# A change to a kernel

A Trainium2 kernel in Tile for eight cores. Each change is traced through the code before it is run; then its result is given, and at the end why.

## The inputs

From the reference program:

~~~python
D_MODEL = 1024
BATCH = 1
SEQ = 1024
DEPTH = 1
DEC_BATCH = 1
DEC_SEQ = 256
PAST_LEN = 128
F32 = jnp.float32
HEAD_DIM = 64
MIX_WIDTH = D_MODEL
N_HEADS_A = MIX_WIDTH // (2 * HEAD_DIM)
WIDTH_A = N_HEADS_A * HEAD_DIM
N_HEADS_B = MIX_WIDTH // (2 * HEAD_DIM)
N_KV_B = N_HEADS_B // 4
WIDTH_B = N_HEADS_B * HEAD_DIM
KV_WIDTH_B = N_KV_B * HEAD_DIM
IN_COLS = 3 * WIDTH_A + WIDTH_B + 2 * KV_WIDTH_B
SPLITS = (WIDTH_A, 2 * WIDTH_A, 3 * WIDTH_A, 3 * WIDTH_A + WIDTH_B, 3 * WIDTH_A + WIDTH_B + KV_WIDTH_B)
DILATED_PATTERNS = ((128, 1), (512, 4), (2048, 16))
ROPE_THETA = 500000.0
ROPE_DIMS_A = HEAD_DIM // 4
AXIAL_THETA = 10000.0
GRID_W = 64
Q_BLOCK = 128
N_GROUPS = 4
EXPERTS_PER_GROUP = 8
N_EXPERTS = N_GROUPS * EXPERTS_PER_GROUP
TOP_K_IN_GROUP = 2
D_EXPERT = D_MODEL // 2
MOE_BLOCK = 128
EPS = 1e-6
NEG = -1e30
kernel_name = 'hybrid_dilated_axial_hmoe_encoder'
_drawn_inputs = setup_float32
def setup_float32(seed: int = 0) -> dict:
    key = jax.random.key(0)
    ks = jax.random.split(key, 26)
    D = D_MODEL
    nrm = jax.random.normal
    return {
        'x_prompt': nrm(ks[0], (BATCH, SEQ, D), F32),
        'x_sample': nrm(ks[1], (DEC_BATCH, DEC_SEQ, D), F32),
        'c_prompt': nrm(ks[2], (BATCH, D), F32),
        'c_sample': nrm(ks[3], (DEC_BATCH, D), F32),
        'ln1_g': 1.0 + 0.05 * nrm(ks[4], (DEPTH, D), F32),
        'ln2_g': 1.0 + 0.05 * nrm(ks[5], (DEPTH, D), F32),
        'w_ada': 0.5 * D ** -0.5 * nrm(ks[6], (DEPTH, D, 6 * D), F32),
        'b_ada': 0.02 * nrm(ks[7], (DEPTH, 6 * D), F32),
        'w_in': D ** -0.5 * nrm(ks[8], (DEPTH, D, IN_COLS), F32),
        'w_out': MIX_WIDTH ** -0.5 * nrm(ks[9], (DEPTH, MIX_WIDTH, D), F32),
        'qn_g': 1.0 + 0.05 * nrm(ks[10], (DEPTH, HEAD_DIM), F32),
        'kn_g': 1.0 + 0.05 * nrm(ks[11], (DEPTH, HEAD_DIM), F32),
        'on_a_g': 1.0 + 0.05 * nrm(ks[12], (DEPTH, WIDTH_A), F32),
        'on_b_g': 1.0 + 0.05 * nrm(ks[13], (DEPTH, WIDTH_B), F32),
        'w_rg': D ** -0.5 * nrm(ks[14], (DEPTH, D, N_GROUPS), F32),
        'b_rg': 0.01 * nrm(ks[15], (DEPTH, N_GROUPS), F32),
        'w_re': D ** -0.5 * nrm(ks[16], (DEPTH, D, N_EXPERTS), F32),
        'b_re': 0.01 * nrm(ks[17], (DEPTH, N_EXPERTS), F32),
        'w1': D ** -0.5 * nrm(ks[18], (DEPTH, N_EXPERTS, D, D_EXPERT), F32),
        'w3': D ** -0.5 * nrm(ks[19], (DEPTH, N_EXPERTS, D, D_EXPERT), F32),
        'w2': D_EXPERT ** -0.5 * nrm(ks[20], (DEPTH, N_EXPERTS, D_EXPERT, D), F32),
        'lnf_g': 1.0 + 0.05 * nrm(ks[21], (D,), F32),
        'w_adaf': 0.5 * D ** -0.5 * nrm(ks[22], (D, 2 * D), F32),
        'b_adaf': 0.02 * nrm(ks[23], (2 * D,), F32),
    }
def setup_float32(seed=0):
    import zlib
    import numpy as np
    out = dict(_drawn_inputs(seed))
    spreads = {}
    factors = {'ln1_g': 4.974,
     'ln2_g': 3.299,
     'qn_g': 8.0,
     'kn_g': 8.0,
     'on_a_g': 4.43,
     'on_b_g': 4.625,
     'b_rg': 37.895,
     'b_re': 8.0}
    for name, (base, spread) in spreads.items():
        noise = np.random.default_rng([zlib.crc32(name.encode()), seed]).standard_normal(out[name].shape)
        drawn = base * np.exp(spread * noise) if base else spread * noise
        out[name] = jnp.asarray(drawn.astype(out[name].dtype))
    for name, factor in factors.items():
        out[name] = (out[name] * factor).astype(out[name].dtype)
    return out
def setup_inputs():
    return {k: jnp.asarray(v).astype(jnp.bfloat16) for k, v in setup_float32(0).items()}
~~~

## The kernel

This version passes the check below. Parts that the changes do not touch are left out, as marked.

~~~python
import numpy as np
import concourse.bass as bass
from concourse import mybir
from concourse.kernels.custom_comms.mesh import (
    tile_mesh_allgather_device as mesh_ag,
    tile_mesh_alltoall_device as mesh_a2a,
)
from concourse.replica_groups import get_dma_mask_from_physical, logical_to_physical_core_id
from concourse.libnrt import PhysicalAddress
F32 = mybir.dt.float32
BF16 = mybir.dt.bfloat16
F16 = mybir.dt.float16
# ... lines 13 to 17 left out
ds = bass.ds
# ... lines 19 to 24 left out
def _tables():
# ... lines 26 to 34 left out
    cc, sc = tab(tok % 64, 32, f(10000.0))
    cb = np.concatenate([cr, cr, cc, cc], -1)
    sb = np.concatenate([-sr, sr, -sc, sc], -1)
    rope = np.concatenate([a.reshape(128, -1) for a in (ca, sa, cb, sb)], 1)
    d = p[:, None] - (np.arange(1920)[None] - 896)
    m = (abs(d) <= 64) * 1 + ((d % 4 == 0) & (abs(d) <= 256)) + ((d % 16 == 0) & (abs(d) <= 1024))
    mask = np.where(m > 0, np.log(np.maximum(m, 1)), -1e30).astype(f)
# ... lines 42 to 50 left out
    for i, q in enumerate((3, 4, 5, 1)):
# ... lines 52 to 55 left out
    misc = np.concatenate([ident, pad, tri, iota, tokid, sel, tsel.reshape(128, 320), fold, p[:, None] // 32 == np.arange(4), p[:, None] % 32 == np.arange(32)], 1).astype(f)
    return misc, rope, mask
def kernel(tc, ins, outs):
    nc = tc.nc
    misc_np, rope_np, mask_np = _tables()
    misc_d = nc.inline_tensor(misc_np, name="misc_tab")
    rope_d = nc.inline_tensor(rope_np, name="rope_tab")
    mask_d = nc.inline_tensor(mask_np, name="mask_tab")
    V, S, G, T = nc.vector, nc.scalar, nc.gpsimd, nc.tensor
    def rsqrt(out, in0, scale, eps):
        V.tensor_scalar(out=out, in0=in0, scalar1=scale, scalar2=eps, op0=ALU.mult, op1=ALU.add)
        S.activation(out=out, in_=out, func=ACT.Sqrt)
        V.reciprocal(out=out, in_=out)
    def newton(y, v, t, eng):
        V.tensor_scalar(out=y.bitcast(I32), in0=v.bitcast(I32), scalar1=1, scalar2=None, op0=ALU.logical_shift_right)
        V.tensor_scalar(out=y.bitcast(I32), in0=y.bitcast(I32), scalar1=-1.0, scalar2=1597463007.0, op0=ALU.mult, op1=ALU.add)
        for _ in range(3):
            if eng is V:
                V.scalar_tensor_tensor(out=t, in0=y, scalar=-0.5, in1=y, op0=ALU.mult, op1=ALU.mult)
                V.tensor_tensor(out=t, in0=t, in1=v, op=ALU.mult)
                V.scalar_tensor_tensor(out=y, in0=t, scalar=1.5, in1=y, op0=ALU.add, op1=ALU.mult)
            else:
                eng.tensor_tensor(out=t, in0=y, in1=y, op=ALU.mult)
                eng.tensor_tensor(out=t, in0=t, in1=v, op=ALU.mult)
                eng.tensor_scalar(out=t, in0=t, scalar1=-0.5, scalar2=1.5, op0=ALU.mult, op1=ALU.add)
                eng.tensor_tensor(out=y, in0=y, in1=t, op=ALU.mult)
    h2all = nc.dram_tensor("h2all", [1280, 1024], F16)
    pbuf = nc.dram_tensor("pbuf", [1408, 1024], BF16)
    from contextlib import ExitStack
    with ExitStack() as top:
        pp = top.enter_context(tc.tile_pool(name="pp", bufs=1))
        ps = top.enter_context(tc.psum_pool(name="ps", bufs=2))
        def ps_s():
            return ps.tile([128, 1024], F32, tag="s", name="ps_s")
        def ps_s3(shape, dt=F32):
            return ps.tile(shape, dt, tag="s", name="ps_s3")
        def ps_t(shape, dt):
            return ps.tile(shape, dt, tag="t", name="ps_t")
        def ps_o(shape, dt=F32):
            return ps.tile(shape, dt, tag="o", name="ps_o")
        qk_cm = tc.tile_pool(name="qk", bufs=1)
# ... lines 97 to 104 stand in the diff
        xT = p1.tile([128, 8, 1280], BF16, name="xT")
        xsrc = [ins["x_prompt"][0][i * 128 : (i + 1) * 128, :] for i in range(8)]
        xsrc += [ins["x_sample"][0][i * 128 : (i + 1) * 128, :] for i in range(2)]
# ... lines 108 to 116 stand in the diff
        def load_mod(q):
            src = w_ada if q < 6 else w_adaf
            base = (q if q < 6 else q - 6) * 1024
            nc.sync.dma_start(out=wa[:, :, q, :], in_=src[:, :, ds(pid * 128 + base, 128)])
# ... lines 121 to 143 stand in the diff
        iotaF = tabs[:, 128:256]
# ... lines 145 to 193 stand in the diff
        V.tensor_scalar_add(cf[:], cf[:], 1.0)
        V.reciprocal(out=cf[:], in_=cf[:])
        V.tensor_mul(cf[:], cf[:], ctv)
        cs4 = pp.tile([128, 8, 4], F16, name="cs4")
        cfv = cf[:].rearrange("p (s k) -> p k s", s=2)
        V.tensor_copy(out=cs4[:, :, 0:2], in_=cfv)
        V.tensor_sub(cs4[:, :, 2:4], cfv, cs4[:, :, 0:2])
        pv = ps_t([128, 24], BF16)
        T.transpose(pv[:], vrow[:], identB[0:24, 0:24])
        vec = pp.tile([128, 24], F32, name="vec")
        V.tensor_copy(out=vec[:], in_=pv[:])
        modc = pp.tile([128, 8, 8, 2], F32, name="modc")
        def do_mod(q0, q1):
            n = q1 - q0
            pm = ps_o([128, n, 4])
            for q in range(n):
                for kc in range(8):
                    T.matmul(pm[:, q, :], lhsT=wa[:, kc, q0 + q, :], rhs=cs4[:, kc, :], start=(kc == 0), stop=(kc == 7))
            ml = pp.tile([128, n, 2], F32, name=f"ml{q0}")
            V.tensor_tensor(out=ml[:], in0=pm[:, :, 0:2], in1=vec[:, q0:q1].unsqueeze(2).to_broadcast([128, n, 2]), op=ALU.add)
            V.tensor_tensor(out=ml[:], in0=pm[:, :, 2:4], in1=ml[:], op=ALU.add)
            pr = ps_o([2 * n, 128])
            T.transpose(pr[:], ml[:].rearrange("p q s -> p (q s)"), identF)
            row = pp.tile([2 * n, 128], F32, name=f"mrow{q0}")
            V.tensor_copy(out=row[:], in_=pr[:])
            allm = p1.tile([2 * n, 8, 128], F32, name=f"mall{q0}")
            mesh_ag(tc, allm[:], row[:], "R a c -> S a R c", replica_groups=RG)
            return allm
        def use_mod(q0, q1, allm):
            n = q1 - q0
            pt = ps_t([128, 8, 2 * n], F32)
            for r in range(8):
                T.transpose(pt[:, r, :], allm[:, r, :], identF[0 : 2 * n, 0 : 2 * n])
            V.tensor_copy(out=modc[:, :, q0:q1, :], in_=pt[:].rearrange("p r (q s) -> p r q s", s=2))
        SH1, SC1, G1, SH2, SC2, G2, SHF, SCF = range(8)
        def gain(q, vo, name):
            t = pp.tile([128, 8, 2], F32, name=name)
            V.scalar_tensor_tensor(
# ... lines 232 to 238 stand in the diff
            for k in range(8):
                T.transpose(pt[:, k, :], xts[i][:, k * 128 : (k + 1) * 128], identB[:])
            V.tensor_copy(out=xT[:, :, i * 128 : (i + 1) * 128], in_=pt[:])
        def x_square(i):
# ... lines 243 to 254 stand in the diff
        cosB = rope[:, 160:800].rearrange("p (t d) -> p t d", d=64)
        sinB = rope[:, 800:1440].rearrange("p (t d) -> p t d", d=64)
# ... lines 257 to 272 stand in the diff
        cosA = rope[:, 0:80].rearrange("p (t d) -> p t d", d=8)
        sinA = rope[:, 80:160].rearrange("p (t d) -> p t d", d=8)
        def qkv_mm(t):
            pq = ps_s()
            for j in range(2):
# ... lines 278 to 285 stand in the diff
            for j in range(2):
                tt = t + j
                V.scalar_tensor_tensor(out=proj[:, tt, :], in0=pq[:, j * 512 : j * 512 + 384], scalar=rx[:, tt : tt + 1], in1=biasb[:, s, :], op0=ALU.mult, op1=ALU.add)
        def rope_calc(t0):
            t1 = t0 + 2
            n = t1 - t0
            xa = proj[:, t0:t1, 0:128].rearrange("p t (g d) -> p t g d", g=2)
            x1, x2 = xa[:, :, :, 0:8], xa[:, :, :, 8:16]
            ca = cosA[:, t0:t1].unsqueeze(2).to_broadcast([128, n, 2, 8])
            sa = sinA[:, t0:t1].unsqueeze(2).to_broadcast([128, n, 2, 8])
            tm = [p1.tile([128, n, 2, 8], F32, tag=f"ra{i}", name="ra") for i in range(4)]
            G.tensor_tensor(out=tm[0][:], in0=x1, in1=ca, op=ALU.mult)
            G.tensor_tensor(out=tm[1][:], in0=x2, in1=sa, op=ALU.mult)
            G.tensor_tensor(out=tm[2][:], in0=x1, in1=sa, op=ALU.mult)
            G.tensor_tensor(out=tm[3][:], in0=x2, in1=ca, op=ALU.mult)
            G.tensor_tensor(out=x1, in0=tm[0][:], in1=tm[1][:], op=ALU.subtract)
            G.tensor_tensor(out=x2, in0=tm[2][:], in1=tm[3][:], op=ALU.add)
            xb = proj[:, t0:t1, 128:256]
            sq = p1.tile([128, n, 128], F32, tag="sq", name="sq")
            S.activation(out=sq[:], in_=xb, func=ACT.Square)
            st = p1.tile([128, n, 2], F32, tag="st", name="st")
            V.tensor_reduce(out=st[:], in_=sq[:].rearrange("p t (g d) -> p t g d", g=2), axis=AX.X, op=ALU.add)
            rsqrt(st[:], st[:], 1.0, 64 * EPS)
            t2 = p1.tile([128, n, 128], F32, tag="t2", name="t2")
            xs = xb.rearrange("p t (h w i) -> p t h w i", h=4, w=2)
            t2v = t2[:].rearrange("p t (h w i) -> p t h w i", h=4, w=2)
            sg = sinG[:, t0:t1].rearrange("p t g (h w i) -> p t (g h) w i", h=2, w=2)
            for w in range(2):
                G.tensor_tensor(out=t2v[:, :, :, w, :], in0=xs[:, :, :, 1 - w, :], in1=sg[:, :, :, w, :], op=ALU.mult)
            V.tensor_tensor(out=sq[:], in0=xb, in1=cosG[:, t0:t1].rearrange("p t g d -> p t (g d)"), op=ALU.mult)
            V.tensor_add(sq[:], sq[:], t2[:])
            V.tensor_tensor(
                out=xb.rearrange("p t (g d) -> p t g d", g=2),
                in0=sq[:].rearrange("p t (g d) -> p t g d", g=2),
                in1=st[:].unsqueeze(3).to_broadcast([128, n, 2, 64]),
                op=ALU.mult,
            )
            pr = proj[:, t0:t1, 0:256].rearrange("p t (h g d) -> p t h g d", h=2, g=2)
            stg = qk.tile([128, n, 2, 3, 2, 64], F16, tag="stg", bufs=2, name="stg")
            for h in range(2):
                q, kk = pr[:, :, h, 0, :], pr[:, :, h, 1, :]
                S.copy(out=stg[:, :, h, 0, 0, :], in_=q)
                S.copy(out=stg[:, :, h, 2, 0, :], in_=kk)
                G.tensor_copy(out=stg[:, :, h, 0, 1, :], in_=stg[:, :, h, 0, 0, :])
                V.tensor_sub(stg[:, :, h, 1, 0, :], q, stg[:, :, h, 0, 0, :])
                V.tensor_sub(stg[:, :, h, 2, 1, :], kk, stg[:, :, h, 2, 0, :])
                G.tensor_copy(out=stg[:, :, h, 1, 1, :], in_=stg[:, :, h, 1, 0, :])
            vv = proj[:, t0:t1, 256:384]
            S.copy(out=vh[:, t0:t1, :], in_=vv)
            rope_calc.last = st
            return stg
        def rope_T(t0, stg):
            t1 = t0 + 2
            for h in range(2):
                pt = ps_t([128, 3, 2, 128], F16)
                for a in range(3):
                    for t in range(2):
                        T.transpose(pt[:, a, t, :], stg[:, t, h, a].rearrange("p c d -> p (c d)"), identH[:])
# ... lines 344 to 380 stand in the diff
        pq = qkv_mm(2)
        qkv_out(2, pq)
        st0 = rope_calc(0)
        for i in range(4, 8):
            x_square(i)
        x_rms(4, 8)
        x_tile(6)
        x_tile(7)
        pq = qkv_mm(4)
        qkv_out(4, pq)
# ... lines 391 to 393 left out
        x_tile(8)
        x_tile(9)
        xown = pp.tile([128, 8, 160], BF16, name="xown")
        nc.sync.dma_start(out=xown[:, :, 0:128], in_=xT[:, :, ds(pid * 128, 128)])
        nc.sync.dma_start(out=xown[:, :, 128:160], in_=xT[:, :, ds(pid * 32 + 1024, 32)])
        fold(1)
        x_square(8)
        x_square(9)
        x_rms(8, 10)
        pq = qkv_mm(6)
        qkv_out(6, pq)
        rope_T(2, st2)
        st4 = rope_calc(4)
        pq = qkv_mm(8)
        qkv_out(8, pq)
        rope_T(4, st4)
        mallH = qk.tile([12, 1024], F16, name="mallH")
        S.copy(out=mallH[:], in_=mall[:].rearrange("a r c -> a (r c)"))
# ... lines 412 to 415 left out
        warm = pp.tile([1, 1], F32, name="warm")
        S.activation(out=warm[:], in_=rope_calc.last[0:1, 0, 0:1], func=ACT.Exp, scale=0.0)
        p1_cm.__exit__(None, None, None)
        def wload(pool, name, inner, e0=0, e1=4, late=None):
            kk = 4096 // inner
            t = pool.tile([128, e1 - e0, kk, inner], BF16, name=f"sb_{name}_{e0}")
            for e in range(e0, e1):
                if late is not None:
                    edge = t[0:64, e - e0].rearrange("p (c k) n -> p c k n", c=4)[:, :, 0, 0:2]
                    tc.keep_in_program_order(G.tensor_copy(out=edge, in_=late[0:64, 0:4, 0:2]))
                src = ins[name][0][e].rearrange("(k p) n -> p k n", p=128)
# ... lines 427 to 437 left out
        nc.sync.dma_start(out=grid[:], in_=misc_d[:, 1115:1151])
        Wst = []
        for h in range(2):
            t = wo.tile([128, 4, 1024], BF16, name=f"Wout{h}")
            src = ins["w_out"][0][h * 512 : (h + 1) * 512, :].rearrange("(r q d) n -> r d q n", q=4, d=16)
# ... lines 443 to 451 left out
        sh2 = pp.tile([128, 2, 8, 2], F16, name="sh2")
        def fold_router():
            awf = at.tile([128, 2, 8, 36], F32, tag="sm", bufs=2, name="awf")
            for s in range(2):
                G.tensor_tensor(out=awf[:, s], in0=Wr[:], in1=a2[:, :, s : s + 1].to_broadcast([128, 8, 36]), op=ALU.mult)
            G.tensor_copy(out=aWr[:, 0], in_=awf[:])
            G.tensor_tensor(out=aWr[:, 1], in0=awf[:], in1=aWr[:, 0], op=ALU.subtract)
            G.tensor_copy(out=sh2[:, 0], in_=modc[:, :, SH2, :])
            G.tensor_tensor(out=sh2[:, 1], in0=modc[:, :, SH2, :], in1=sh2[:, 0], op=ALU.subtract)
        def make_router():
            pc2 = ps_o([2, 36])
            T.matmul(pc2[:], lhsT=onesB[0:1, 0:2], rhs=brow[:], start=True, stop=False)
            for hl in range(2):
                for m in range(8):
                    T.matmul(pc2[:], lhsT=sh2[:, hl, m, :], rhs=Wr[:, m, :], start=False, stop=(hl == 1 and m == 7))
            crow = pp.tile([2, 2, 36], F16, name="crow")
            V.tensor_copy(out=crow[:, 0], in_=pc2[:])
            V.tensor_tensor(out=crow[:, 1], in0=pc2[:], in1=crow[:, 0], op=ALU.subtract)
            pcb = ps_o([128, 2, 36])
            for s in range(2):
                for hl in range(2):
                    T.matmul(pcb[:, s, :], lhsT=selH[:, s * 128 : (s + 1) * 128], rhs=crow[:, hl], start=(hl == 0), stop=(hl == 1))
# ... lines 474 to 478 left out
        G.tensor_copy(out=mallR, in_=mallH[:])
        def make_row(q, eng):
            pt = ps_s()
            for c in range(2):
                T.matmul(pt[0:80, c * 512 : (c + 1) * 512], lhsT=tselH[:, q, :], rhs=mallR[:, c * 512 : (c + 1) * 512], start=True, stop=True)
            if q == 2:
                V.scalar_tensor_tensor(out=rowb[:, q, :], in0=pt[0:80, :], scalar=1.0, in1=lnfb[:], op0=ALU.add, op1=ALU.mult)
            else:
                eng(out=rowb[:, q, :], in_=pt[0:80, :])
# ... lines 488 to 490 left out
        nc.sync.dma_start(out=lnfb[:], in_=ins["lnf_g"].rearrange("(o n) -> o n", o=1).to_broadcast([80, 1024]))
        epsT = late.tile([128, 1], F32, name="epsT")
        G.memset(epsT[:], EPS)
        onesF = at.tile([128, 128], F32, name="onesF")
        G.memset(onesF[:], 1.0)
        class Q:
            def __init__(self, n, h, t0, i, nk):
                self.n, self.h, self.t0, self.i, self.nk, self.L = n, h, t0, i, nk, nk * 128
            def scores(self):
                h, t0, L = self.h, self.t0, self.L
                self.sc = ps_s()
                qt = slice((t0 + self.i) * 128, (t0 + self.i + 1) * 128)
                for c in range(0, L, 512):
                    w = min(512, L - c)
                    kk = slice(t0 * 128 + c, t0 * 128 + c + w)
                    T.matmul(self.sc[:, c : c + w], lhsT=qs[h][:, 0, qt], rhs=qs[h][:, 2, kk], start=True, stop=False)
                    T.matmul(self.sc[:, c : c + w], lhsT=qs[h][:, 1, qt], rhs=qs[h][:, 2, kk], start=False, stop=True)
            def rowmax(self):
# ... lines 509 to 519 left out
                else:
                    self.src = self.sc
                    V.tensor_reduce(out=self.nm[:], in_=self.sc[:, :L], axis=AX.X, op=ALU.max, negate=True)
# ... lines 523 to 528 left out
            def flip(self):
                self.pt = ps_t([128, 8, 128], F16)
                for k in range(self.nk):
                    T.transpose(self.pt[:, k, :], self.p[:, k * 128 : (k + 1) * 128], identH[:])
            def evac(self):
# ... lines 534 to 536 left out
                S.copy(out=b[:], in_=self.pt[:, 5:8])
                self.pT = [a[:, k, :] for k in range(5)] + [b[:, k, :] for k in range(3)]
            def pv(self):
                hs = slice(self.h * 64, self.h * 64 + 64)
                self.po = ps_o([128, 64])
# ... lines 542 to 550 left out
            def send(self):
                pt = ps_o([64, 128])
                T.transpose(pt[:], self.ob[:], identF)
                S.activation(out=osend[self.h][:, self.t0 + self.i, 0:128], in_=pt[:], func=ACT.Copy, scale=gsc[0:64, self.h : self.h + 1])
        class Pair:
            def __init__(self, n, h):
                self.n, self.h = n, h
            def scores(self):
                h = self.h
                self.sc = ps_s()
                kk = slice(1024, 1280)
                for i in range(2):
                    qt = slice(1024 + i * 128, 1152 + i * 128)
                    for a in range(2):
                        T.matmul(self.sc[:, i * 256 : i * 256 + 256], lhsT=qs[h][:, a, qt], rhs=qs[h][:, 2, kk], start=(a == 0), stop=(a == 1))
            def rowmax(self):
                self.nm = at.tile([128, 2], F32, tag="nm2", bufs=2, name="nm2")
                if self.h == 0:
                    mx = at.tile([128, 2], F32, tag="mx2", bufs=1, name="mx2")
                    sm = at.tile([128, 1024], F32, tag="sm", bufs=2, name="sm")
                    for i in range(2):
                        mo, c = 896 - i * 128, slice(i * 256, i * 256 + 256)
                        V.tensor_tensor_reduce(
                            out=sm[:, c], in0=self.sc[:, c], in1=mask[:, mo : mo + 256], scale=1.0, scalar=-3.0e38, op0=ALU.add, op1=ALU.max, accum_out=mx[:, i : i + 1]
# ... lines 575 to 577 left out
                else:
                    self.src = self.sc
                    V.tensor_reduce(out=self.nm[:], in_=self.sc[:, 0:512].rearrange("p (i k) -> p i k", i=2), axis=AX.X, op=ALU.max, negate=True)
            def exp(self):
                self.den = at.tile([128, 2], F32, tag="den2", bufs=2, name="den2")
                self.p = at.tile([128, 1024], F16, tag="p", bufs=3, name="p")
                for i in range(2):
                    c = slice(i * 256, i * 256 + 256)
# ... lines 586 to 588 left out
            def flip(self):
                self.pt = ps_t([128, 8, 128], F16)
                for k in range(4):
                    T.transpose(self.pt[:, k, :], self.p[:, k * 128 : (k + 1) * 128], identH[:])
# ... lines 593 to 595 left out
            def pv(self):
                hs = slice(self.h * 64, self.h * 64 + 64)
                self.po = ps_o([128, 2, 64])
# ... lines 599 to 601 left out
            def norm(self):
                self.ob = at.tile([128, 2, 64], F32, tag="osb2", bufs=2, name="osb2")
                V.tensor_tensor(out=self.ob[:], in0=self.po[:], in1=self.den[:].unsqueeze(2).to_broadcast([128, 2, 64]), op=ALU.mult)
# ... lines 605 to 608 left out
            def send(self):
                pt = ps_o([64, 2, 128])
                for i in range(2):
                    T.transpose(pt[:, i, :], self.ob[:, i, :], identF)
                S.activation(
                    out=osend[self.h][:, :, 128:160], in_=pt[:].rearrange("p i (r t) -> p (i r) t", t=32), func=ACT.Copy, scale=gsc[0:64, self.h : self.h + 1]
                )
        x2T = late.tile([128, 8, 160], F32, name="x2T")
        class P:
            def __init__(self, h):
                self.h = h
            def spread(self):
                self.tail = at.tile([128, 2, 4], F32, tag="tail", bufs=2, name="tail")
                m4 = grid[:, 0:4].unsqueeze(1).to_broadcast([128, 2, 4])
                V.tensor_tensor(out=self.tail[:], in0=m4, in1=sst[self.h][:, 8:10].unsqueeze(2).to_broadcast([128, 2, 4]), op=ALU.mult)
            def gather(self):
                pst = ps_o([8, 160])
# ... lines 626 to 638 left out
                    cc.wait_inc(cc.sems[1], i1, acquire=[self.orec[:]])
            def rms(self):
                pss = ps_o([128, 160])
                T.matmul(pss[:], lhsT=onesF[0:8, :], rhs=self.ssr[:], start=True, stop=True)
                v, ro, t = (at.tile([128, 160], F32, tag=n, name=n) for n in ("rv", "ro", "rt"))
                if self.h:
                    S.activation(out=v[:], in_=pss[:], func=ACT.Sqrt, scale=1.0 / 512, bias=epsT[:])
# ... lines 646 to 652 stand in the diff
                        sh = [128, m1 - m0, c1 - c0]
                        eng.tensor_tensor(
                            out=self.gr[:, m0:m1, c0:c1],
                            in0=modc[:, m0:m1, G1, s : s + 1].to_broadcast(sh),
                            in1=ro[:, c0:c1].unsqueeze(1).to_broadcast(sh),
                            op=ALU.mult,
                        )
            def mm(self, m0, m1, which=None, psum=None):
                which = range(m0, m1) if which is None else which
                if m0 in which:
                    self.pj = (psum or (ps_o if self.h else ps_s3))([128, m1 - m0, 160])
                    self.ms = slice(m0, m1)
# ... lines 665 to 667 left out
            def add(self):
                ms, gr = self.ms, self.gr
                V.tensor_tensor(out=gr[:, ms], in0=self.pj[:], in1=gr[:, ms], op=ALU.mult)
                V.tensor_tensor(out=x2T[:, ms], in0=gr[:, ms], in1=(x2T if self.h else xown)[:, ms], op=ALU.add)
        tiles = [(0, 0, i, 8) for i in range(2)] + [(0,), (1,)] + [(0, 0, i, 8) for i in range(2, 8)] + [(1, 0, i, 8) for i in range(8)]
        tiles = [(Q if len(a) > 1 else Pair)(n, *a) for n, a in enumerate(tiles)]
        N = len(tiles)
        P0, P1 = P(0), P(1)
        ET = mybir.EngineType
        with tc.manual_schedule(engines={ET.PE, ET.Activation, ET.DVE}):
            for j in range(N + 4):
# ... lines 679 to 687 left out
                if j == 9:
                    P0.spread()
                    P1.spread()
                if at_(3):
                    at_(3).pv()
                if at_(0):
                    at_(0).rowmax()
                if at_(1):
                    at_(1).inv()
                if at_(3):
                    at_(3).norm()
# ... lines 699 to 708 stand in the diff
                    cbias = make_router()
                if j == N:
                    P0.mm(0, 3, (0,))
                if j == N + 2:
                    P0.mm(0, 3, (1, 2))
                if j == 13:
                    P0.gather()
                    P0.exchange()
            P1.gather()
            P1.exchange()
            S.activation(out=warm[:], in_=identF[0:1, 0:1], func=ACT.Sqrt)
# ... lines 720 to 726 stand in the diff
            xsq = at.tile([128, 8, 160], BF16, tag="sm", bufs=2, name="xsq")
            x2h = at.tile([128, 8, 160], F16, tag="sm", bufs=2, name="x2h")
            x2la = at.tile([128, 2, 8, 160], F16, name="x2la")
            x2l, x2a = x2la[:, 0], x2la[:, 1]
            part = ps_t([128, 3, 76], F32)
            xqt = xsq[:].rearrange("p m (q t) -> p m t q", t=2)
            def after(m0, m1):
                ms = slice(m0, m1)
                last = m1 == 8
                S.copy(out=x2h[:, ms], in_=x2T[:, ms])
                S.activation(out=xsq[:, ms], in_=x2T[:, ms], func=ACT.Square)
                (V if last else G).tensor_tensor(out=x2l[:, ms], in0=x2T[:, ms], in1=x2h[:, ms], op=ALU.subtract)
            def modulate(m0, m1, eng):
                ms = slice(m0, m1)
                for s, (c0, c1) in enumerate(((0, 128), (128, 160))):
                    eng.tensor_tensor(out=x2a[:, ms, c0:c1], in0=x2T[:, ms, c0:c1], in1=a2[:, ms, s : s + 1].to_broadcast([128, m1 - m0, c1 - c0]), op=ALU.mult)
            def router_mm(g):
                m0, m1 = groups[g]
                def squares():
                    for j in range(2):
                        for m in range(m0, m1):
                            f = dict(start=m == m0, stop=m == m1 - 1)
                            T.matmul(part[:, g, j : j + 1], lhsT=xsq[:, m, j * 32 : j * 32 + 128], rhs=onesB[:, 0:1], **f)
                        for m in range(m0, m1):
                            f = dict(start=m == m0, stop=m == m1 - 1)
                            T.matmul(part[0:80, g, 74 + j : 75 + j], lhsT=xqt[:, m, j, :], rhs=onesB[:, 0:1], **f)
                def logits():
                    n = m1 - m0
                    for j in range(2):
                        i = 0
                        for m, k in [(m, k) for k in (0, 1) for m in range(m0, m1)] + [(m, 2) for m in range(m0, m1)]:
                            a, hl = ((x2h, 0), (x2h, 1), (x2l, 0))[k]
                            T.matmul(part[:, g, 2 + j * 36 : 38 + j * 36], lhsT=a[:, m, j * 32 : j * 32 + 128], rhs=aWr[:, hl, j, m, :], start=(i == 0), stop=(i == 3 * n - 1))
                            i += 1
                if m1 == 8:
                    logits()
                    squares()
                else:
                    squares()
                    logits()
# ... lines 767 to 772 stand in the diff
            modulate(3, 8, V)
            for i in range(3):
                router_mm(i)
            sums, r2 = late.tile([128, 76], F32, name="sums"), late.tile([128, 4], F32, name="r2")
            pl = sums[:, 2:74].rearrange("p (j e) -> p j e", j=2)
            G.memset(r2[:], 1.0)
            V.tensor_reduce(out=sums[:, 0:74], in_=part[:, :, 0:74].rearrange("p g c -> p c g"), axis=AX.X, op=ALU.add)
            V.tensor_reduce(out=sums[0:80, 74:76], in_=part[0:80, :, 74:76].rearrange("p g c -> p c g"), axis=AX.X, op=ALU.add)
# ... lines 781 to 785 left out
            for t in range(2):
                pt = ps.tile([80, 8, 128], F16, tag="s", name="ps_h")
                for m in range(8):
                    T.transpose(pt[:, m, :], hv[:, m, t, :], identH[:])
# ... lines 790 to 800 left out
        nc.sync.dma_start(out=foldF[:], in_=misc_d[:, 971:1115])
        foldB = kp.tile([128, 144], BF16, name="foldB")
        G.tensor_copy(out=foldB[:], in_=foldF[:])
        x2k = kp.tile([80, 2, 1024], F16, name="x2k")
        x2v = x2T[:].rearrange("p m (q t) -> p m t q", t=2)
        def keep_x2(t):
# ... lines 807 to 809 left out
            S.copy(out=x2k[:, t, :], in_=pt[0:80, :])
# ... lines 811 to 819 left out
        wide = lambda a, n: a[:].to_broadcast([128, 2, n])
        router = tc.manual_schedule(engines={ET.PE, ET.Activation, ET.DVE})
        router.__enter__()
        S.activation(out=hrow[:, 0, :], in_=pth[0], func=ACT.Copy, scale=r2[0:80, 2:3])
        S.activation(out=warm[:], in_=identF[0:1, 0:1], func=ACT.Exp)
        for j in range(2):
            V.scalar_tensor_tensor(out=lg[:, j, :], in0=pl[:, j, :], scalar=r2[:, j : j + 1], in1=cbias[:, j, :], op0=ALU.mult, op1=ALU.add)
        V.tensor_reduce(out=gmax[:], in_=gl, axis=AX.X, op=ALU.max)
        V.tensor_tensor(out=gd[:], in0=gl, in1=wide(gmax, 4), op=ALU.subtract)
        S.activation(out=ge[:], in_=gd[:], func=ACT.Exp)
        V.tensor_scalar(out=pen[:], in0=gd[:], scalar1=0.0, scalar2=-1e30, op0=ALU.is_lt, op1=ALU.mult)
        V.tensor_tensor(out=em[:].rearrange("p j (g e) -> p j g e", g=4), in0=el, in1=pen[:].unsqueeze(3).to_broadcast([128, 2, 4, 8]), op=ALU.add)
        V.tensor_tensor(out=hrow[:, 0, :], in0=hrow[:, 0, :], in1=rowb[:, 3, :], op=ALU.add)
        V.tensor_reduce(out=m1[:], in_=em[:], axis=AX.X, op=ALU.max)
        V.tensor_tensor(out=o1[:], in0=em[:], in1=wide(m1, 32), op=ALU.is_equal)
        V.scalar_tensor_tensor(out=em2[:], in0=o1[:], scalar=-2e30, in1=em[:], op0=ALU.mult, op1=ALU.add)
        V.tensor_reduce(out=m2[:], in_=em2[:], axis=AX.X, op=ALU.max)
        V.tensor_sub(dd[:], m2[:], m1[:])
        S.activation(out=e2[:], in_=dd[:], func=ACT.Exp)
        V.tensor_tensor(out=o2[:], in0=em2[:], in1=wide(m2, 32), op=ALU.is_equal)
        V.tensor_reduce(out=gs[:], in_=ge[:], axis=AX.X, op=ALU.add)
        S.activation(out=hrow[:, 1, :], in_=pth[1], func=ACT.Copy, scale=r2[0:80, 3:4])
        V.scalar_tensor_tensor(out=w1g[:], in0=e2[:], scalar=1.0, in1=gs[:], op0=ALU.add, op1=ALU.mult)
        V.reciprocal(out=w1g[:], in_=w1g[:])
        V.tensor_mul(w2g[:], w1g[:], e2[:])
        V.tensor_tensor(out=o1[:], in0=o1[:], in1=wide(w1g, 32), op=ALU.mult)
        V.tensor_tensor(out=o2[:], in0=o2[:], in1=wide(w2g, 32), op=ALU.mult)
        V.tensor_add(o1[:], o1[:], o2[:])
        pg = ps_o([32, 256])
        for j in range(2):
            T.transpose(pg[:, j * 128 : (j + 1) * 128], o1[:, j, :], identF)
        V.tensor_copy(out=gts[:, 0:128], in_=pg[:, 0:128])
        V.tensor_copy(out=gts[:, 128:160], in_=pg[:, 224:256])
        V.tensor_tensor(out=hrow[:, 1, :], in0=hrow[:, 1, :], in1=rowb[:, 3, :], op=ALU.add)
# ... lines 854 to 865 left out
        mkc = pp.tile([128, 10, 4], F16, name="mkc")
        pos = pp.tile([128, 10, 4], F16, name="pos")
        neg = mid.tile([128, 10, 4], F16, name="neg")
        cnt4 = pp.tile([1, 4], F32, name="cnt4")
        cntf = pp.tile([1, 1], F32, name="cntf")
        cnt = pp.tile([1, 1], U32, name="cnt")
# ... lines 872 to 874 left out
        pgt = ps_o([128, 10, 4])
# ... lines 876 to 878 left out
        V.tensor_scalar(out=mkc[:], in0=pgt[:], scalar1=0.0, scalar2=None, op0=ALU.is_gt)
        V.tensor_scalar(out=neg[:], in0=mkc[:], scalar1=-4096.0, scalar2=4096.0, op0=ALU.mult, op1=ALU.add)
        V.tensor_copy(out=tg[:, :, :, 1], in_=pgt[:])
        V.tensor_copy(out=tg[:, :, :, 2], in_=mkc[:])
        pp_ = ps_o([128, 10, 4])
        T.matmul(flat(pp_[:]), lhsT=triH[:], rhs=flat(mkc[:]), start=True, stop=False)
        for j in range(9):
            T.matmul(pp_[:, j + 1 : 10, :], lhsT=onesH[:], rhs=mkc[:, j, :].unsqueeze(1).to_broadcast([128, 9 - j, 4]), start=False, stop=(j == 8))
        V.tensor_tensor(out=pos[:], in0=pp_[:], in1=neg[:], op=ALU.add)
        make_row(0, S.copy)
        place.__exit__(None, None, None)
        mid_cm.__exit__(None, None, None)
        def count():
            pc = ps_t([1, 40], F32)
            T.matmul(pc[:], lhsT=onesH[:, 0:1], rhs=flat(mkc[:]), start=True, stop=True)
            V.tensor_reduce(out=cnt4[:], in_=pc[:].rearrange("p (j e) -> p e j", e=4), axis=AX.X, op=ALU.add)
# ... lines 895 to 1029 left out
        with tc.collective(replica_groups=RG, shared_outs=[y[:] for y in yall], sems=2) as cc:
# ... lines 1031 to 1040 left out
            for t in range(2):
                for arm in tc.SwitchCoreId([ET.Pool], n=128):
# ... lines 1043 to 1047 left out
                    cc.remote_dma(yall[t][:, rank, :], yo[t][:], remote_sem=cc.sems[t], pid=to.pnc, routing_id=to.rid, dma_engine_mask=route(rank))
# ... lines 1049 to 1052 left out
~~~

## The check

Each version is built for the chip and then run in the instruction-level simulator with its race detector on. The run must end, and the outputs must be finite and agree with the reference within bounds. A version can fail by a data race, a semaphore race, a deadlock, NaN or inf, wrong values, a read of memory that it has not written, or a refusal by the build. The simulator fills memory that was never written with NaN and refuses most reads of bytes that still belong to an earlier tile. Tile gives a tile its slot at its first write; tiles of one tag take their slots in the order in which the code first writes them, while other ready work may be reordered; a deadlock over slots is found when the kernel is built.

## Change 1, to the kernel above

~~~diff
--- before.py
+++ after.py
@@ -97,8 +97,8 @@
         qk = qk_cm.__enter__()
         p1_cm = tc.tile_pool(name="p1", bufs=1)
         p1 = p1_cm.__enter__()
+        pid = nc.sync.partition_id()
         misc = pp.tile([128, 129], F32, name="misc")
-        nc.scalar.dma_start(out=misc[:], in_=misc_d[:, 0:129])
         ct = pp.tile([128, 2, 8], BF16, name="ct")
         nc.sync.dma_start(out=ct[:, 0, :], in_=ins["c_prompt"][0].rearrange("(p k) -> p k", k=8))
         nc.sync.dma_start(out=ct[:, 1, :], in_=ins["c_sample"][0].rearrange("(p k) -> p k", k=8))
@@ -108,9 +108,6 @@
         xts = [p1.tile([128, 1024], BF16, name=f"xt{i}") for i in range(10)]
         def load_x(i):
             nc.sync.dma_start(out=xts[i][:], in_=xsrc[i])
-        for i in range(3):
-            load_x(i)
-        pid = nc.sync.partition_id()
         wa = p1.tile([128, 8, 8, 128], BF16, name="wa")
         w_ada = ins["w_ada"][0].rearrange("(p k) n -> p k n", k=8)
         w_adaf = ins["w_adaf"].rearrange("(p k) n -> p k n", k=8)
@@ -121,23 +118,55 @@
         vrow = pp.tile([24, 128], BF16, name="vrow")
         V.memset(vrow[:], 0.0)
         r128 = lambda a: a.rearrange("(r j) -> r j", j=128)
+        nc.sync.dma_start(out=misc[:], in_=misc_d[:, 0:129])
+        load_mod(0)
+        load_mod(1)
         nc.sync.dma_start(out=vrow[0:6, :], in_=ins["b_ada"][0].rearrange("(q n) -> q n", n=1024)[:, ds(pid * 128, 128)])
         nc.sync.dma_start(out=vrow[6:8, :], in_=ins["b_adaf"].rearrange("(q n) -> q n", n=1024)[:, ds(pid * 128, 128)])
-        load_mod(0)
-        load_mod(1)
-        nc.scalar.dma_start(out=vrow[8:16, :], in_=r128(ins["ln1_g"][0]))
-        nc.scalar.dma_start(out=vrow[16:24, :], in_=r128(ins["ln2_g"][0]))
+        nc.sync.dma_start(out=vrow[8:16, :], in_=r128(ins["ln1_g"][0]))
+        nc.sync.dma_start(out=vrow[16:24, :], in_=r128(ins["ln2_g"][0]))
+        load_x(0)
+        load_x(1)
         W = p1.tile([128, 8, 384], BF16, name="W")
         win = ins["w_in"][0].rearrange("(k p) n -> p k n", p=128)
         kv = pid // 4
-        def load_W():
+        def load_W(k0, k1):
             for i, off in enumerate((pid * 64, pid * 64 + 512, pid * 64 + 1536, kv * 64 + 2048, pid * 64 + 1024, kv * 64 + 2176)):
-                nc.sync.dma_start(out=W[:, :, i * 64 : i * 64 + 64], in_=win[:, :, ds(off, 64)])
-        load_W()
-        for i in range(3, 10):
-            load_x(i)
+                nc.sync.dma_start(out=W[:, k0:k1, i * 64 : i * 64 + 64], in_=win[:, k0:k1, ds(off, 64)])
+        load_W(0, 4)
         tabs = p1.tile([128, 842], F32, name="tabs")
-        nc.sync.dma_start(out=tabs[:], in_=misc_d[:, 129:971])
+        rope = p1.tile([128, rope_np.shape[1]], F32, name="rope")
+        gq = p1.tile([128, 2, 64], BF16, name="gq")
+        gown = pp.tile([64, 2], BF16, name="gown")
+        mask = qk.tile([128, 1920], F32, name="mask")
+        Wr = pp.tile([128, 8, 36], BF16, name="Wr")
+        brow = pp.tile([1, 36], BF16, name="brow")
+        zero = p1.tile([128, 1024], BF16, name="zero")
+        def late_loads():
+            for i in range(6):
+                tc.keep_in_program_order(G.memset(W[0:1, 4, i * 64 : i * 64 + 1], 0.0))
+            load_W(4, 8)
+            load_x(2)
+            load_x(3)
+            nc.sync.dma_start(out=tabs[:], in_=misc_d[:, 129:971])
+            nc.sync.dma_start(out=rope[:], in_=rope_d[:, :])
+            nc.sync.dma_start(out=gq[:, 0, :], in_=ins["qn_g"][0:1, :].to_broadcast([128, 64]))
+            nc.sync.dma_start(out=gq[:, 1, :], in_=ins["kn_g"][0:1, :].to_broadcast([128, 64]))
+            for i in range(4, 8):
+                load_x(i)
+            for q in range(2, 8):
+                load_mod(q)
+            load_x(8)
+            load_x(9)
+            for h, name in enumerate(("on_a_g", "on_b_g")):
+                nc.sync.dma_start(out=gown[:, h : h + 1], in_=ins[name][0][ds(pid * 64, 64)].rearrange("(j o) -> j o", o=1))
+            nc.sync.dma_start(out=mask[:], in_=mask_d[:, :])
+            nc.sync.dma_start(out=Wr[:, :, 0:4], in_=ins["w_rg"][0].rearrange("(k p) n -> p k n", p=128))
+            nc.sync.dma_start(out=Wr[:, :, 4:36], in_=ins["w_re"][0].rearrange("(k p) n -> p k n", p=128))
+            nc.sync.dma_start(out=brow[:, 0:4], in_=ins["b_rg"][:, :])
+            nc.sync.dma_start(out=brow[:, 4:36], in_=ins["b_re"][:, :])
+            for i in range(11):
+                nc.sync.dma_start(out=pbuf[i * 128 : (i + 1) * 128, :], in_=zero[:])
         identF = misc[:, 0:128]
         padF = misc[:, 128:129]
         triF = tabs[:, 0:128]
@@ -145,49 +174,28 @@
         tokidF = tabs[:, 256:266]
         selF = tabs[0:2, 266:522]
         tselF = tabs[0:12, 522:842]
-        gown = pp.tile([64, 2], BF16, name="gown")
-        for h, name in enumerate(("on_a_g", "on_b_g")):
-            nc.sync.dma_start(out=gown[:, h : h + 1], in_=ins[name][0][ds(pid * 64, 64)].rearrange("(j o) -> j o", o=1))
-        gsc = pp.tile([65, 2], F32, name="gsc")
-        G.memset(gsc[:], 1.0)
-        G.tensor_copy(out=gsc[0:64, :], in_=gown[:])
-        rope = p1.tile([128, rope_np.shape[1]], F32, name="rope")
-        nc.sync.dma_start(out=rope[:], in_=rope_d[:, :])
-        gq = p1.tile([128, 2, 64], BF16, name="gq")
-        nc.sync.dma_start(out=gq[:, 0, :], in_=ins["qn_g"][0:1, :].to_broadcast([128, 64]))
-        nc.sync.dma_start(out=gq[:, 1, :], in_=ins["kn_g"][0:1, :].to_broadcast([128, 64]))
-        for q in range(2, 8):
-            load_mod(q)
-        mask = qk.tile([128, 1920], F32, name="mask")
-        nc.sync.dma_start(out=mask[:], in_=mask_d[:, :])
-        Wr = pp.tile([128, 8, 36], BF16, name="Wr")
-        nc.sync.dma_start(out=Wr[:, :, 0:4], in_=ins["w_rg"][0].rearrange("(k p) n -> p k n", p=128))
-        nc.sync.dma_start(out=Wr[:, :, 4:36], in_=ins["w_re"][0].rearrange("(k p) n -> p k n", p=128))
-        brow = pp.tile([1, 36], BF16, name="brow")
-        nc.sync.dma_start(out=brow[:, 0:4], in_=ins["b_rg"][:, :])
-        nc.sync.dma_start(out=brow[:, 4:36], in_=ins["b_re"][:, :])
-        zero = p1.tile([128, 1024], BF16, name="zero")
-        tc.keep_in_program_order(G.memset(zero[:], 0.0))
-        for i in range(11):
-            nc.sync.dma_start(out=pbuf[i * 128 : (i + 1) * 128, :], in_=zero[:])
         identB = pp.tile([128, 128], BF16, name="identB")
         V.tensor_copy(out=identB[:], in_=identF)
         identH = pp.tile([128, 128], F16, name="identH")
         V.tensor_copy(out=identH[:], in_=identF)
+        gsc = pp.tile([64, 2], F32, name="gsc")
         triH = pp.tile([128, 128], F16, name="triH")
-        G.tensor_copy(out=triH[:], in_=triF)
         iotaH = pp.tile([128, 128], F16, name="iotaH")
-        G.tensor_copy(out=iotaH[:], in_=iotaF)
         onesH = pp.tile([128, 128], F16, name="onesH")
-        G.memset(onesH[:], 1.0)
         onesB = pp.tile([128, 128], BF16, name="onesB")
-        G.memset(onesB[:], 1.0)
         selH = pp.tile([2, 256], F16, name="selH")
-        V.tensor_copy(out=selH[:], in_=selF)
         tselH = pp.tile([12, 4, 80], F16, name="tselH")
-        G.tensor_copy(out=tselH[:].rearrange("p q t -> p (q t)"), in_=tselF)
         tg = pp.tile([128, 10, 4, 3], F16, name="tg")
-        G.tensor_copy(out=tg[:, :, :, 0], in_=tokidF.unsqueeze(2).to_broadcast([128, 10, 4]))
+        def late_constants():
+            G.memset(zero[:], 0.0)
+            G.tensor_copy(out=gsc[:], in_=gown[:])
+            G.tensor_copy(out=triH[:], in_=triF)
+            G.tensor_copy(out=iotaH[:], in_=iotaF)
+            G.memset(onesH[:], 1.0)
+            G.memset(onesB[:], 1.0)
+            G.tensor_copy(out=selH[:], in_=selF)
+            G.tensor_copy(out=tselH[:].rearrange("p q t -> p (q t)"), in_=tselF)
+            G.tensor_copy(out=tg[:, :, :, 0], in_=tokidF.unsqueeze(2).to_broadcast([128, 10, 4]))
         cf = pp.tile([128, 16], F32, name="cf")
         ctv = ct[:].rearrange("p s k -> p (s k)")
         S.activation(out=cf[:], in_=ctv, func=ACT.Exp, scale=-1.0)
@@ -232,7 +240,6 @@
                 out=t[:], in0=modc[:, :, q, :], scalar=1.0, in1=vec[:, vo : vo + 8].unsqueeze(2).to_broadcast([128, 8, 2]), op0=ALU.add, op1=ALU.mult
             )
             return t
-        V.tensor_scalar_mul(W[:, :, 0:64], W[:, :, 0:64], 0.125)
         ssq = pp.tile([128, 10], F32, name="ssq")
         def x_tile(i):
             pt = ps_t([128, 8, 128], BF16)
@@ -243,12 +250,12 @@
             junk = p1.tile([128, 1024], BF16, tag="sq", name="junk")
             S.activation(out=junk[:], in_=xts[i][:], func=ACT.Square, accum_out=ssq[:, i : i + 1])
         aWh = p1.tile([128, 2, 8, 384], F16, name="aWh")
-        aWl = p1.tile([128, 2, 8, 384], BF16, name="aWl")
+        aWl = p1.tile([128, 2, 8, 256], BF16, name="aWl")
         def fold(s):
             for kc in range(8):
                 sc = a1[:, kc, s : s + 1]
                 S.activation(out=aWh[:, s, kc, :], in_=W[:, kc, :], func=ACT.Copy, scale=sc)
-                V.scalar_tensor_tensor(out=aWl[:, s, kc, :], in0=W[:, kc, :], scalar=sc, in1=aWh[:, s, kc, :], op0=ALU.mult, op1=ALU.subtract)
+                V.scalar_tensor_tensor(out=aWl[:, s, kc, :], in0=W[:, kc, 0:256], scalar=sc, in1=aWh[:, s, kc, 0:256], op0=ALU.mult, op1=ALU.subtract)
         rx = pp.tile([128, 10], F32, name="rx")
         def x_rms(c0, c1):
             rsqrt(rx[:, c0:c1], ssq[:, c0:c1], 1.0 / 1024, EPS)
@@ -257,16 +264,17 @@
         cosG = p1.tile([128, 10, 2, 64], F32, name="cosG")
         sinG = p1.tile([128, 10, 2, 64], F32, name="sinG")
         gqf = p1.tile([128, 2, 64], F32, name="gqf")
-        V.tensor_copy(out=gqf[:, 0, :], in_=gq[:, 0, :])
-        V.tensor_scalar_mul(gqf[:, 1, :], gq[:, 1, :], 8.0)
         gsw = p1.tile([128, 2, 64], F32, name="gsw")
         gv = gqf[:].rearrange("p g (h w i) -> p (g h) w i", h=2, w=2)
         sv = gsw[:].rearrange("p g (h w i) -> p (g h) w i", h=2, w=2)
-        V.tensor_copy(out=sv[:, :, 0, :], in_=gv[:, :, 1, :])
-        V.tensor_copy(out=sv[:, :, 1, :], in_=gv[:, :, 0, :])
-        for g in range(2):
-            G.tensor_tensor(out=cosG[:, :, g, :], in0=cosB, in1=gqf[:, g, :].unsqueeze(1).to_broadcast([128, 10, 64]), op=ALU.mult)
-            G.tensor_tensor(out=sinG[:, :, g, :], in0=sinB, in1=gsw[:, g, :].unsqueeze(1).to_broadcast([128, 10, 64]), op=ALU.mult)
+        def rope_gains():
+            V.tensor_copy(out=gqf[:, 0, :], in_=gq[:, 0, :])
+            V.tensor_scalar_mul(gqf[:, 1, :], gq[:, 1, :], 8.0)
+            V.tensor_copy(out=sv[:, :, 0, :], in_=gv[:, :, 1, :])
+            V.tensor_copy(out=sv[:, :, 1, :], in_=gv[:, :, 0, :])
+            for g in range(2):
+                G.tensor_tensor(out=cosG[:, :, g, :], in0=cosB, in1=gqf[:, g, :].unsqueeze(1).to_broadcast([128, 10, 64]), op=ALU.mult)
+                G.tensor_tensor(out=sinG[:, :, g, :], in0=sinB, in1=gsw[:, g, :].unsqueeze(1).to_broadcast([128, 10, 64]), op=ALU.mult)
         proj = p1.tile([128, 10, 384], F32, name="proj")
         qs = [qk.tile([128, 3, 1280], F16, name=f"qs_{h}") for h in range(2)]
         vh = qk.tile([128, 10, 128], F16, name="vh")
@@ -278,8 +286,11 @@
                 tt = t + j
                 s = 0 if tt < 8 else 1
                 for kc in range(8):
-                    T.matmul(pq[:, j * 512 : j * 512 + 384], lhsT=xT[:, kc, tt * 128 : (tt + 1) * 128], rhs=aWh[:, s, kc, :], start=(kc == 0), stop=False)
-                    T.matmul(pq[:, j * 512 : j * 512 + 384], lhsT=xT[:, kc, tt * 128 : (tt + 1) * 128], rhs=aWl[:, s, kc, :], start=False, stop=(kc == 7))
+                    parts = [(aWh[:, s, kc, :], 384), (aWl[:, s, kc, :], 256)]
+                    for i, (w, n) in enumerate(parts if kc < 7 else parts[::-1]):
+                        T.matmul(
+                            pq[:, j * 512 : j * 512 + n], lhsT=xT[:, kc, tt * 128 : (tt + 1) * 128], rhs=w, start=(kc == 0 and i == 0), stop=(kc == 7 and i == 1)
+                        )
             return pq
         def qkv_out(t, pq):
             s = 0 if t < 8 else 1
@@ -344,37 +355,46 @@
                 (S.copy if h else V.tensor_copy)(out=qs[h][:, :, t0 * 128 : t1 * 128], in_=pt[:].rearrange("p a t q -> p a (t q)"))
         order = tc.manual_schedule(engines={mybir.EngineType.PE})
         order.__enter__()
-        for i in range(3):
+        for i in range(2):
             x_tile(i)
             x_square(i)
         mall0 = do_mod(0, 2)
-        x_tile(3)
-        x_square(3)
-        x_rms(0, 4)
+        late_loads()
         use_mod(0, 2, mall0)
         a1 = gain(SC1, 8, "a1")
-        shh = pp.tile([128, 8, 2], F16, name="shh")
-        shl = pp.tile([128, 8, 2], F16, name="shl")
-        V.tensor_copy(out=shh[:], in_=modc[:, :, SH1, :])
-        V.tensor_sub(shl[:], modc[:, :, SH1, :], shh[:])
-        pb = ps_o([2, 384])
-        k = 0
-        for cs in (shh, shl):
-            for kc in range(8):
-                T.matmul(pb[:], lhsT=cs[:, kc, :], rhs=W[:, kc, :], start=(k == 0), stop=(k == 15))
-                k += 1
-        brh = pp.tile([2, 384], F16, name="brh")
-        brl = pp.tile([2, 384], F16, name="brl")
-        V.tensor_copy(out=brh[:], in_=pb[:])
-        V.tensor_sub(brl[:], pb[:], brh[:])
+        sh4 = pp.tile([128, 8, 4], F16, name="sh4")
+        V.tensor_copy(out=sh4[:, :, 0:2], in_=modc[:, :, SH1, :])
+        V.tensor_sub(sh4[:, :, 2:4], modc[:, :, SH1, :], sh4[:, :, 0:2])
+        for c in (slice(0, 4), slice(4, 8)):
+            V.tensor_scalar_mul(W[:, c, 0:64], W[:, c, 0:64], 0.125)
         fold(0)
         pq = qkv_mm(0)
+        pbc = ps_o([128, 3, 4])
+        for c in range(3):
+            for kc in range(8):
+                T.matmul(pbc[:, c, :], lhsT=W[:, kc, c * 128 : (c + 1) * 128], rhs=sh4[:, kc, :], start=(kc == 0), stop=(kc == 7))
+        bc = pp.tile([128, 3, 2], F32, name="bc")
+        bhl = pp.tile([128, 2, 3, 2], F16, name="bhl")
+        V.tensor_copy(out=bc[:], in_=pbc[:, :, 0:2])
+        V.tensor_tensor(out=bc[:], in0=pbc[:, :, 2:4], in1=bc[:], op=ALU.add)
+        V.tensor_copy(out=bhl[:, 0], in_=bc[:])
+        V.tensor_sub(bhl[:, 1], bc[:], bhl[:, 0])
         biasb = p1.tile([128, 2, 384], F32, name="biasb")
         for s in range(2):
             pbb = ps_o([128, 384])
-            T.matmul(pbb[:], lhsT=selH[:, s * 128 : (s + 1) * 128], rhs=brh[:], start=True, stop=False)
-            T.matmul(pbb[:], lhsT=selH[:, s * 128 : (s + 1) * 128], rhs=brl[:], start=False, stop=True)
+            for c in range(3):
+                for hl in range(2):
+                    T.matmul(
+                        pbb[:, c * 128 : (c + 1) * 128], lhsT=bhl[:, hl, c, s : s + 1].to_broadcast([128, 128]), rhs=identH[:], start=(hl == 0), stop=(hl == 1)
+                    )
             S.copy(out=biasb[:, s, :], in_=pbb[:])
+        x_rms(0, 2)
+        for i in range(2, 4):
+            x_tile(i)
+            x_square(i)
+        x_rms(2, 4)
+        rope_gains()
+        late_constants()
         qkv_out(0, pq)
         x_tile(4)
         x_tile(5)
@@ -646,7 +666,7 @@
                     V.reciprocal(out=ro[:], in_=v[:])
                 else:
                     V.tensor_scalar(out=v[:], in0=pss[:], scalar1=1.0 / 512, scalar2=EPS, op0=ALU.mult, op1=ALU.add)
-                    newton(ro[:], v[:], t[:], V)
+                    newton(ro[:], v[:], t[:], G)
                 self.gr = at.tile([128, 8, 160], F32, tag="gr", name="gr")
                 for m0, m1, eng in ((0, 3, V if self.h else G), (3, 8, G)):
                     for s, (c0, c1) in enumerate(((0, 128), (128, 160))):
@@ -699,10 +719,10 @@
                 if at_(4):
                     at_(4).send()
                     at_(4).square()
-                if j == 16:
-                    P0.rms()
                 if at_(1):
                     at_(1).flip()
+                if j == 15:
+                    P0.rms()
                 if j == 3:
                     fold_router()
                 if j == 8:
@@ -720,7 +740,6 @@
             P0.add()
             P0.mm(3, 6)
             P0.add()
-            make_row(3, S.copy)
             P0.mm(6, 8, psum=ps_o)
             P0.add()
             P1.rms()
@@ -767,6 +786,8 @@
             groups = ((0, 3), (3, 6), (6, 8))
             for i, g in enumerate(groups):
                 P1.mm(*g)
+                if i == 0:
+                    make_row(3, S.copy)
                 P1.add()
                 after(*g)
             modulate(0, 3, G)
~~~

### Trace

1. Hunks in order.
- `pid` is read earlier; the `misc` load leaves the scalar queue.
- `for i in range(3): load_x(i)` goes.
- The start loads now all use `nc.sync`: `misc`, `load_mod(0)`, `load_mod(1)`, `vrow`, `load_x(0)`, `load_x(1)`, `load_W(0, 4)`. The others move into `late_loads()`, among them six one-element memsets on `W[0:1, 4, ...]` and eleven stores `zero` to `pbuf`.
- Constants move into `late_constants()`, the memset of `zero` included. `gsc` goes from 65 to 64 rows. `selH` moves from V to G.
- `W` scaling moves to after `a1` and is split in two halves.
- `aWl` shrinks from 384 to 256 columns, with `fold` and `qkv_mm`.
- `cosG`/`sinG` work becomes `rope_gains()`.
- The bias is now made with `sh4`, `pbc` (tag o), `bc`, `bhl`, `pbb` (tag o).
- `newton` in `P.rms` gets G; `P0.rms()` goes from j=16 to j=15, behind `flip`.
- `make_row(3, S.copy)` moves behind `P1.mm(0, 3)`.

2. Start loads. Does anything before `late_loads()` read a late buffer? The calls in the PE-ordered part are `x_tile(0)`, `x_tile(1)`, `x_square` of the same, and `do_mod(0, 2)`. They read `xts[0..1]`, `identB` and `identF` (from `misc`), `wa[:, :, 0..1]`, `cs4` (from `ct`), and `vec` (from `vrow`). `vrow` rows 0:6, 6:8, 8:16 and 16:24 are all loaded on sync before the `pv` transpose. Each is written ahead in program order, so this part is consistent.

3. `W`. `load_W(0, 4)` writes kc 0..3 in six column blocks. `late_loads` then writes `W[0:1, 4, i * 64]` for i = 0..5 and `load_W(4, 8)` overwrites kc 4..7 whole. The memset bytes lie within each DMA's destination, so each of the six DMAs follows its memset by a write-after-write dependence that Tile tracks. Readers (`V.tensor_scalar_mul`, `fold(0)`, `pbc`) come after. Scaling covers slices 0:4 and 4:8 once each, so columns 0:64 are multiplied by 0.125 once. No fault.

4. `late_loads()` against the moved constants. Sources and their readers:
- `tabs` is loaded there and read in `late_constants()` (`triF`, `iotaF`, `selF`, `tselF`, `tokidF`).
- `rope` and `gq` are loaded there and read in `rope_gains()`.
- `gown` is loaded there and read by the `gsc` copy.
- `xts[2]`, `xts[3]` are loaded there; `x_tile(2)` follows the bias.
- `zero` goes the other way: the loop `nc.sync.dma_start(out=pbuf[i * 128 : (i + 1) * 128, :], in_=zero[:])` reads it there.

Who writes `zero` before that loop? The tile is made by `zero = p1.tile([128, 1024], BF16, name="zero")`. The removed line was `tc.keep_in_program_order(G.memset(zero[:], 0.0))`, in front of the loop. The only write printed now is `G.memset(zero[:], 0.0)`, first line of `late_constants()`.

5. The call order settles whether definitions or calls matter. The calls read: `mall0 = do_mod(0, 2)`, `late_loads()`, `use_mod(...)`, `fold(0)`, `qkv_mm(0)`, the bias block, `x_rms(2, 4)`, `rope_gains()`, `late_constants()`, `qkv_out(0, pq)`. The Python bodies issue instructions only when called, so the eleven stores (i = 0 writes rows 0..127, i = 5 rows 640..767, i = 10 rows 1280..1407) are traced before the memset. Could Tile turn this around? Dependences come from access history: a later write is placed behind an earlier read, so the memset waits for the stores, never the reverse. At the first store `zero` has had no write, so it has neither a value nor a slot. The bytes are NaN fill, or bytes of another tile. The unseen lines between the definition and the call lie inside the `cf`, `do_mod` and `x_tile` material; lines 19 to 55 left out precede the tile. Nothing printed fills it. This is a read of unwritten memory on every schedule.

6. Consequence in `pbuf`: NaN in all 1408 rows unless overwritten. The users of `pbuf` are in lines left out. The read itself comes first, in the stores.

7. Bias arithmetic. `pbc[:, c, :]` = 128 columns of W against four columns (hi, lo of two samples). `start` at kc=0 of c=1 clears bits of the whole bank, per the Trainium skill's PSUM page, not data, and group c=0 has ended, so its values stand. `bc` adds hi and lo, then `bhl` splits into F16. In `pbb`, `lhsT` is one column broadcast to 128 with step 0 and `rhs=identH[:]`, so each output row is `bhl[n]`: column c*128+n receives its bias on all partitions. The three groups in one bank run one after the other. Each add takes one PSUM input. The values hold.

8. PSUM slots of tag o: `pbc`, `pbb` (s=0), `pbb` (s=1) with two buffers. `pbc` is released after the two reads into `bc`, which precede the `pbb` matmuls anyway. `pq` in tag s stays live until `qkv_out(0, pq)`; the next `ps_s` is `qkv_mm(2)`, second slot. No cycle.

9. `qkv_mm`. kc=0: `aWh` 384 wide with start, then `aWl` 256 wide adds to columns whose bits are set. kc=7 reversed: `aWl` 256 first, `aWh` 384 last with stop. All columns covered. Columns 256:384 lose the low part of W; `vh` is F16 anyway, so the added error is of the same order.

10. `newton(..., G)`: the two shift/multiply lines remain on V; the loop runs `eng.tensor_tensor` and `eng.tensor_scalar` on `ro`, `v`, `t`, all SBUF from `at`. In this branch `pss` is read only by V. GpSimd touches no PSUM. Legal.

11. `P0.rms()` at j=15: `P0.exchange()` was issued at j=13. Tile 9, the last of head 0, has `send` at j=13, ahead of `P0.gather()`. So `ssr` is produced without needing PE work after j=15. No cycle appears in the printed lines; the exchange's own waits are left out.

12. `make_row(3)`: `ps_s` has `tselH` and `mallR` written long before; `P1.mm` uses `ps_o` and `part` is tag t. `rowb[:, 3]` is read later in the router. `gsc` is used only as `gsc[0:64, ...]` in the printed lines. Both close.

13. Weighing. The one certain fault is the loop storing `zero` to `pbuf` in `late_loads()`, issued before its only write in `late_constants()`. It does not depend on the schedule, since Tile orders that write behind the reads. It should show as a read of never-written memory, ahead of any NaN downstream; a refusal by the builder for a tile with no slot is the lesser possibility. The forecast is a failure by uninitialised read.

Verdict before the run: it reads memory that it has not written, or goes out of bounds (chance of passing: 4 in 100).

### Result

The version read memory that it had not written, or went out of bounds.

~~~text
concourse.bass_interp.WorkerFailure: Worker process crashed during simulation: 1 (exit code 1), 2 (exit code 1), 3 (exit code 1), 4 (exit code 1), 5 (exit code 1), 6 (exit code 1), 7 (exit code 1), 8 (exit code 1)
Worker 1 raised RuntimeError: Attempt to read data for sbuf tensor zero_149 (id: 29) accessed memory that's uninitialized
(The other workers' errors are in this exception's `raised`, and on stderr.)
~~~

## Trying a fix

Steps 4 and 5 of the trace found this fault. The message's `zero_149` is the tile `zero`, read uninitialized by the eleven `pbuf` stores in `late_loads()`, whose only memset sits in the later `late_constants()`. The memset has to be issued ahead of those stores again.

~~~diff
--- before.py
+++ after.py
@@ -166,4 +166,5 @@
             nc.sync.dma_start(out=brow[:, 0:4], in_=ins["b_rg"][:, :])
             nc.sync.dma_start(out=brow[:, 4:36], in_=ins["b_re"][:, :])
+            tc.keep_in_program_order(G.memset(zero[:], 0.0))
             for i in range(11):
                 nc.sync.dma_start(out=pbuf[i * 128 : (i + 1) * 128, :], in_=zero[:])
@@ -188,5 +189,4 @@
         tg = pp.tile([128, 10, 4, 3], F16, name="tg")
         def late_constants():
-            G.memset(zero[:], 0.0)
             G.tensor_copy(out=gsc[:], in_=gown[:])
             G.tensor_copy(out=triH[:], in_=triF)
~~~

With the memset directly before the loop, all eleven stores read written bytes, and the form with `tc.keep_in_program_order` is the one the passing version used. The memset waits for nothing but its place behind the six one-element memsets on `W`. The remaining risk is a second fault that the early stop hid, in the reordered loads, the new bias block, the `newton` call on G or the moved `P0.rms()`; the trace found none there. Chance of passing: 77 in 100.

The patched version passed the check.

The run confirms that the eleven stores now read written bytes and that no second fault stops this check; the patched version was not run on a chip. The patch cures the fault. It gives up the late place of one memset and keeps it in program order ahead of the stores; the rest of the change stands. The printed code shows no other such place to mend.

## Why change 1 failed

The rule comes from the check: a DMA store such as these may not read SBUF memory that was never written. `zero = p1.tile(...)` only declares a tile, and Tile orders accesses by their history in the order of the calls, so a write issued later waits for the earlier reads and cannot feed them.

Before the change, `tc.keep_in_program_order(G.memset(zero[:], 0.0))` ahead of the loop protected these stores.

On a chip (not run) the stores would copy whatever SBUF held into all 11 × 128 = 1408 rows of `pbuf`. Whether outputs suffer is unclear, because the readers of `pbuf` are left out.

The trace in hindsight. The forecast was right; step 5 decided it, by call order.

- Step 1: the six one-element memsets on `W` did not move into `late_loads()`; they are new in change 1.
- Step 5: "The unseen lines between the definition and the call": there are none, every line there is printed.
- Step 6's NaN rows were not reached; the read was refused.
- Step 9: "the low part of W": `aWl` holds the F16 rounding residue of the scaled product.

Step 11 rested on the left-out `at_` and exchange lines. The patched version's pass bears out the verdicts of steps 7 to 12 for the simulator only.

To carry over. When loads and constants are moved into helper functions called later, list for each tile its first write and first read in call order, including tiles that serve as the source of a DMA store.
